# A change to a kernel

A Trainium2 kernel in raw Bass for eight cores. Each change is traced through the code before it is run; then its result is given, and at the end why.

## The inputs

From the reference program:

~~~python
D_MODEL = 1024
BATCH = 8
SEQ = 2048
DEPTH = 1
DEC_BATCH = 128
DEC_SEQ = 4
PAST_LEN = 16384
PAGE_SIZE = 128
D_MIX = D_MODEL
D_POOL = D_MIX // 2
D_CONV = D_MIX - D_POOL
POOL_WINDOWS = (2, 4, 8, 16)
N_POOL_GROUPS = len(POOL_WINDOWS)
POOL_GC = D_POOL // N_POOL_GROUPS
POOL_BUF = max(POOL_WINDOWS) - 1
N_CONV_HEADS = 8
CONV_HEAD_DIM = D_CONV // N_CONV_HEADS
CONV_W = 3
D_FF = 2816
D_IN_PROJ = D_POOL + 3 * D_CONV
RMS_EPS = 1e-6
kernel_name = 'hybrid_pool_shortconv_convffn_step'
def setup_inputs(seed: int = 0) -> dict:
    key = jax.random.key(seed)
    ks = jax.random.split(key, 24)
    f32 = jnp.float32
    nrm = lambda k, s, sc: jax.random.normal(k, s, f32) * sc
    return {
        'x_prompt': nrm(ks[0], (BATCH, SEQ, D_MODEL), 1.0),
        'x_sample': nrm(ks[1], (DEC_BATCH, DEC_SEQ, D_MODEL), 1.0),
        'state_pool': nrm(ks[2], (DEPTH, DEC_BATCH, POOL_BUF, D_POOL), 1.0),
        'state_conv': nrm(ks[3], (DEPTH, DEC_BATCH, CONV_W - 1, D_CONV), 1.0),
        'state_ffn': nrm(ks[4], (DEPTH, DEC_BATCH, CONV_W - 1, 2 * D_FF), 1.0),
        'c_prompt': nrm(ks[5], (BATCH, D_MODEL), 1.0),
        'c_sample': nrm(ks[6], (DEC_BATCH, D_MODEL), 1.0),
        'w_ada': nrm(ks[7], (DEPTH, D_MODEL, 6 * D_MODEL), 0.02),
        'b_ada': nrm(ks[8], (DEPTH, 6 * D_MODEL), 0.02),
        'g_pre_mix': 1.0 + nrm(ks[9], (DEPTH, D_MODEL), 0.05),
        'g_post_mix': 1.0 + nrm(ks[10], (DEPTH, D_MODEL), 0.05),
        'g_pre_ffn': 1.0 + nrm(ks[11], (DEPTH, D_MODEL), 0.05),
        'g_post_ffn': 1.0 + nrm(ks[12], (DEPTH, D_MODEL), 0.05),
        'w_in': nrm(ks[13], (DEPTH, D_MODEL, D_IN_PROJ), D_MODEL ** -0.5),
        'pool_w': nrm(ks[14], (DEPTH, N_POOL_GROUPS, POOL_GC, POOL_GC), POOL_GC ** -0.5),
        'pool_scale': 1.0 + nrm(ks[15], (DEPTH, D_POOL), 0.1),
        'conv_w': nrm(ks[16], (DEPTH, CONV_W, D_CONV), CONV_W ** -0.5),
        'w_out': nrm(ks[17], (DEPTH, D_MIX, D_MODEL), D_MIX ** -0.5),
        'ffn_w_up': nrm(ks[18], (DEPTH, D_MODEL, 2 * D_FF), D_MODEL ** -0.5),
        'ffn_conv_w': nrm(ks[19], (DEPTH, CONV_W, 2 * D_FF), CONV_W ** -0.5),
        'ffn_w_down': nrm(ks[20], (DEPTH, D_FF, D_MODEL), D_FF ** -0.5),
    }
~~~

## The kernel

This version passes the check below. Parts that the changes do not touch are left out, as marked.

~~~python
import numpy as np
from contextlib import ExitStack
import concourse.bass as bass
import concourse.mybir as mybir
from concourse.bass_utils import run_bass_kernel_spmd
F32 = mybir.dt.float32
BF16 = mybir.dt.bfloat16
AF = mybir.ActivationFunctionType
ALU = mybir.AluOpType
NCORES = 8
D = 1024
KC = 8
T = 2048
NS = 16
DS = 4
TS = NS * DS
# ... lines 17 to 21 left out
WIN = (2, 4, 8, 16)
PB = 15
NV = 196
V_GPRE = 0
V_GFFN = 8
V_BADA = 16
V_PSC = 48
# ... lines 29 to 34 left out
class Region:
# ... lines 36 to 40 left out
    def alias(self, olds):
        for o in olds:
            if o.w is not None:
                self.r.append(o.w)
            self.r.extend(o.r)
# ... lines 46 to 50 left out
class Op:
    __slots__ = ("eng", "fn", "deps", "order", "sig", "need", "dma", "sem", "n", "idx", "cost", "nbytes", "start", "fin")
# ... lines 53 to 59 left out
        self.eng = eng
# ... lines 61 to 67 left out
    def activation(self, out=None, in_=None, func=None, bias=None, scale=None, accum_out=None):
        self.us += 0.2 + 0.0008 * _free(in_) + (0.2 if accum_out is not None else 0.0) + (0.1 if scale is not None else 0.0)
# ... lines 70 to 79 left out
    def tensor_scalar(self, out, a, s1, s2, op0, op1=None):
        self._vec(out, 0.17, 0.0006)
# ... lines 82 to 93 left out
class Sched:
# ... lines 95 to 102 left out
        o.eng = eng
# ... lines 104 to 136 left out
    def op(self, eng, fn, reads=(), writes=(), deps=()):
        return self._mk(eng, fn, reads, writes, deps)
    def dma(self, eng, fn, sem, n, reads=(), writes=(), deps=()):
# ... lines 140 to 221 left out
    def emit(self, eng, e):
        waited = {}
        for o in self.ops[eng]:
# ... lines 225 to 229 left out
            for s, v in need.items():
                if waited.get(s, 0) < v:
# ... lines 232 to 247 left out
def mm_group(out_ap, lhs_list, rhs_list):
    def fn(e):
        n = len(lhs_list)
        inst = None
        for i in range(n):
            inst = e.matmul(out_ap, lhs_list[i], rhs_list[i], start=(i == 0), stop=(i == n - 1))
        return inst
    return fn
def mm_part(out_ap, lhs_list, rhs_list, first, last):
    def fn(e):
        n = len(lhs_list)
        inst = None
        for i in range(n):
            inst = e.matmul(out_ap, lhs_list[i], rhs_list[i], start=(first and i == 0), stop=(last and i == n - 1))
        return inst
    return fn
def tr_group(outs, ins, ident):
    def fn(e):
        inst = None
        for o, i in zip(outs, ins):
            inst = e.transpose(o, i, ident)
        return inst
    return fn
def build_program():
# ... lines 272 to 279 left out
    stp_d = din("st_pool", [128, 4 * NS * (PB + DS)])
# ... lines 281 to 286 left out
    pw_d = din("pool_w", [128, 512])
# ... lines 288 to 300 left out
    arena = es.enter_context(nc.sbuf_tensor("arena", [128, ARENA_BYTES // 2], BF16))
    cur = [0]
    place = {}
    def alloc(shape, dtype):
        esz = 4 if dtype == F32 else 2
        n = 1
        for s in shape[1:]:
            n *= s
        off = cur[0]
        cur[0] += (n * esz + 31) // 32 * 32
        assert cur[0] <= ARENA_BYTES, ("SBUF arena overflow", cur[0])
        ap = arena[:, off // 2: off // 2 + n * esz // 2]
        if dtype == F32:
            ap = ap.bitcast(F32)
        if len(shape) == 3:
            ap = ap.rearrange("p (a b) -> p a b", b=shape[2])
        elif len(shape) == 4:
            ap = ap.rearrange("p (a b c) -> p a b c", b=shape[2], c=shape[3])
        if shape[0] < 128:
            ap = ap[0:shape[0]]
        place[id(ap)] = (off, off + n * esz)
        return ap
    def overlap(lo, hi, olds):
        return [r for ap, regs in olds if place[id(ap)][0] < hi and lo < place[id(ap)][1] for r in regs]
    VECS = alloc([128, NV], F32)
    VD = alloc([128, 16], F32)
    CTS = alloc([128, KC, 18], F32)
    SC = alloc([128, KC, 18], BF16)
    G18 = alloc([18, D], F32)
    G1T = alloc([128, KC, 17], F32)
    S1T = alloc([128, KC, 17], F32)
# ... lines 332 to 335 left out
    INVC = alloc([128, 4, 16], F32)
# ... lines 337 to 350 left out
    TMP = alloc([128, D], F32)
    IDF = TMP[:, 0:128]
    h2a_off = cur[0]
    H2A = alloc([128, KC, 1024], BF16)
    end = cur[0]
    cur[0] = h2a_off
    ROWB1 = alloc([128, D], F32)
    ROWG1 = alloc([128, D], F32)
    assert cur[0] <= end
    cur[0] = end
    win_off = cur[0]
    WINP = alloc([128, KC, 512], BF16)
# ... lines 363 to 369 stand in the diff
    TT_ = [alloc([128, VW], F32) for _ in range(2)]
    SBW = NS * (PB + DS)
    TP = [alloc([128, SBW], F32) for _ in range(2)]
    QB = [alloc([128, 514], F32) for _ in range(4)]
    XC = alloc([128, 512], F32)
    ACC = alloc([128, 512], F32)
    VS = alloc([128, 4, NS, PB + DS], F32)
    QS = alloc([128, 4, NS, 2 + DS], F32)
    XCS = alloc([128, TS], F32)
    ACCS = alloc([128, TS], F32)
    XN1 = [alloc([128, D], BF16) for _ in range(4)]
    x_end = max(cur[0], x_off + 4 * 4096 + NPAIR * 2 * (1024 + TS))
# ... lines 382 to 386 left out
    PADA = [alloc([128, KC, 256], BF16) for _ in range(8)]
    assert cur[0] <= y_end
    cur[0] = y_end
    BYS = alloc([128, KC, TS], BF16)
    GT1P = alloc([128, D], F32)
    GT1S = alloc([128, D], F32)
    XN2 = [alloc([128, D], BF16) for _ in range(4)]
    p1_end = cur[0]
    XNS = QB[0].bitcast(BF16)[:, 0:D]
    G2COLS = 1024 + TS
# ... lines 397 to 401 left out
    TSB = [alloc([128, 4, TS], F32) for _ in range(2)]
# ... lines 403 to 421 left out
    PS = es.enter_context(nc.psum_tensor("ps", [128, 8, 512], F32))
    def psb(b):
        return PS[:, b, :].bitcast(BF16)
# ... lines 425 to 427 left out
    K = Sched()
    R = Region
    r_ps = [R("ps%d" % i) for i in range(8)]
# ... lines 431 to 436 left out
    r_tmp = R("tmp")
    r_vecs, r_vd, r_sc, r_idb, r_invc, r_eps = [R(n) for n in
                                                             ("vecs", "vd", "sc", "idb", "invc", "eps")]
    r_g1, r_s1, r_g2, r_s2 = R("g1"), R("s1"), R("g2"), R("s2")
    r_gt1, r_gt = R("gt1"), R("gt")
# ... lines 442 to 450 left out
    def release_xt(i):
        assert i not in xt_free
        xt_free.append(i)
# ... lines 454 to 477 left out
    def dma1(eng, out_ap, in_ap, reads=(), writes=(), sem=None, deps=()):
        return K.dma(eng, lambda e: [e.dma_start(out=out_ap, in_=in_ap)], sem if sem is not None else next_misc(), 1,
                     reads=reads, writes=writes, deps=deps)
    def flat(ap):
        return ap.rearrange("p k n -> p (k n)")
    def ring_load(src):
        i = ring_i[0] % RING_N
        ring_i[0] += 1
        dma1("pool", flat(RING[i]), src, writes=[r_ring[i]], sem=s_ring[i])
        return i
    def tile_rows(t):
        return (t * 128, 128) if t < 16 else (T, TS)
    ST_SS1, ST_RS1, ST_SSM, ST_RSM, ST_SS2, ST_RS2, ST_SSF, ST_RSF = range(8)
    r_stat = [[R("stat%d_%d" % (k, t)) for t in range(17)] for k in range(8)]
    def rms_act(src_ap, rows, k_ss, k_rs, t, src_regs, junk, r_junk):
        K.op("act", lambda e: e.activation(out=junk, in_=src_ap, func=AF.Square, accum_out=STAT[0:rows, k_ss, t:t + 1]),
             reads=src_regs, writes=[r_stat[k_ss][t], r_junk])
        K.op("act", lambda e: e.activation(out=STAT[0:rows, k_rs, t:t + 1], in_=STAT[0:rows, k_ss, t:t + 1],
                                           func=AF.Sqrt, bias=EPSB[0:rows, :], scale=1.0 / D),
# ... lines 497 to 500 left out
    def load_x(t, src_d, reads=(), deps=(), eng="sp"):
        r0, rows = tile_rows(t)
        xi = next_xt()
        dma1(eng, XT[xi][0:rows, :], src_d[r0:r0 + rows, :], reads=reads, writes=[r_xt[xi]], sem=s_xt[xi] if eng == "sp" else None, deps=deps)
        return xi
    dma1("sp", CTS, cT_d.rearrange("(kc p) s -> p kc s", p=128), writes=[r_sc])
    dma1("sp", IDF, ident_d, writes=[r_tmp])
    dma1("sp", VECS, vecs_d, writes=[r_vecs])
    r_poolw = R("poolw")
    r_win = [R("win%d" % i) for i in range(5)]
    r_wout = [R("wout%d" % i) for i in range(2)]
    r_xn1 = [R("xn1_%d" % i) for i in range(4)]
    r_xn2 = [R("xn2_%d" % i) for i in range(4)]
    r_xns = R("xns")
    xload = {}
    def h_load(t, eng="sp"):
        xload[t] = load_x(t, x_d, eng=eng)
    def h_buf(t):
        return (XN2[0], r_xn2[0]) if t == 16 else (XN1[t % 4], r_xn1[t % 4])
    def h_act(t):
        r0, rows = tile_rows(t)
        xi = xload[t]
        xn, r_xn = h_buf(t)
        rms_act(XT[xi][0:rows, :], rows, ST_SS1, ST_RS1, t, [r_xt[xi]], xn[0:rows, :], r_xn)
    def h_dve(t):
        r0, rows = tile_rows(t)
        xi = xload.pop(t)
        xn, r_xn = h_buf(t)
        rms_recip(rows, ST_RS1, t)
        if 8 <= t < 16:
            K.op("act", lambda e: e.activation(out=xn[0:rows, :], in_=XT[xi][0:rows, :], func=AF.Copy, scale=STAT[0:rows, ST_RS1, t:t + 1]),
                 reads=[r_xt[xi], r_stat[ST_RS1][t]], writes=[r_xn])
        else:
            K.op("dve", lambda e: e.tensor_scalar(xn[0:rows, :], XT[xi][0:rows, :], STAT[0:rows, ST_RS1, t:t + 1], None, ALU.mult),
                 reads=[r_xt[xi], r_stat[ST_RS1][t]], writes=[r_xn])
        release_xt(xi)
    for t in range(4):
        h_load(t)
    ada = {}
    r_pada = [R("pada%d" % i) for i in range(8)]
    def ada_src(vec, p):
        k = vec * 4 + p
        if vec < 2:
            return wada1_d[k * 128:(k + 1) * 128, :]
        return wada2_d[(k - 8) * 256:(k - 7) * 256, :].rearrange("(a q) n -> q a n", q=128)
    def ada_load(vec, p, deps=()):
        i = ada_i[0] % 2
# ... lines 548 to 564 stand in the diff
        for g, w in enumerate(WIN):
            for t in range(w - 1):
                inst = e.memset(INVC[:, g, t:t + 1], 1.0 / (t + 1))
            inst = e.memset(INVC[:, g, w - 1:16], 1.0 / w)
        return inst
    K.op("dve", _invc, writes=[r_invc])
    K.op("act", lambda e: e.activation(out=SC, in_=CTS, func=AF.Silu), reads=[r_sc], writes=[r_sc])
    K.op("dve", lambda e: e.tensor_copy(IDB, IDF), reads=[r_tmp], writes=[r_idb])
    def _vd(e):
        e.tensor_scalar(VD[:, 0:8], VECS[:, V_BADA + 8:V_BADA + 16], 1.0, None, ALU.add)
# ... lines 575 to 586 stand in the diff
    r_tp = [R("tp%d" % i) for i in range(2)]
    r_xc, r_acc, r_xcs, r_accs = R("xc"), R("acc"), R("xcs"), R("accs")
    r_vs = [R("vs%d" % i) for i in range(4)]
    r_qs = [R("qs%d" % i) for i in range(4)]
    r_rows1, r_rows2 = R("rows1"), R("rows2")
    r_hb = [[R("hb%d_%d" % (i, k)) for k in range(4)] for i in range(2)]
    r_hs = R("hs")
    r_by = [[R("by%d_%d" % (c, k)) for k in range(KC)] for c in range(4)]
    r_bys = [R("bys%d" % k) for k in range(KC)]
    def _z(e):
        inst = None
        for g in range(4):
            inst = e.memset(VB[g][:, 0:16], 0.0)
        for j in range(4):
            inst = e.memset(QB[j][:, 0:2], 0.0)
        for i in range(2):
            inst = e.memset(TP[i], 0.0)
        return inst
    K.op("pool", _z, writes=r_vb + r_qb + r_tp)
# ... lines 606 to 622 stand in the diff
        for kk in range(2):
            for tt in range(4):
                outs.append(psb(bank)[:, kk * 512 + tt * 128:kk * 512 + (tt + 1) * 128])
                ins.append(xns[tt][:, (2 * gi + kk) * 128:(2 * gi + kk + 1) * 128])
        K.op("pe", tr_group(outs, ins, IDB), reads=r_xns_ + [r_idb], writes=[r_ps[bank]])
    def h_ev(gi, bank, eng, GT, ST, r_mod, dst, c0, r_dst):
        def f(e):
            inst = None
            for kk in range(2):
                kc = 2 * gi + kk
                o_, i_ = dst[:, kc, c0:c0 + 512], psb(bank)[:, kk * 512:(kk + 1) * 512]
                if eng == "act":
                    inst = e.activation(out=o_, in_=i_, func=AF.Identity, bias=ST[:, kc, 0:1], scale=GT[:, kc, 0:1])
                else:
                    inst = e.tensor_scalar(o_, i_, GT[:, kc, 0:1], ST[:, kc, 0:1], ALU.mult, ALU.add)
            return inst
        K.op(eng, f, reads=[r_ps[bank]] + r_mod, writes=[r_dst])
    def samp_tr_ev(bank, xn, r_xn, GT, ST, r_mod, dst, c0, r_dst):
        K.op("pe", tr_group([psb(bank)[:, kc * 128:kc * 128 + TS] for kc in range(KC)],
                            [xn[0:TS, kc * 128:(kc + 1) * 128] for kc in range(KC)], IDB[0:TS, 0:TS]),
             reads=[r_xn, r_idb], writes=[r_ps[bank]])
        src = psb(bank).rearrange("p (k n) -> p k n", k=KC)[:, :, 0:TS].rearrange("p k (s r) -> p k s r", r=DS)
        o_ = dst[:, :, c0:c0 + TS].rearrange("p k (s r) -> p k s r", r=DS)
        chain(K, "dve", [lambda e: e.tensor_tensor(o_, src, GT[:, :, 1:17].unsqueeze(3).to_broadcast([128, KC, NS, DS]), ALU.mult),
                         lambda e: e.tensor_tensor(o_, o_, ST[:, :, 1:17].unsqueeze(3).to_broadcast([128, KC, NS, DS]), ALU.add)],
              [r_ps[bank]] + r_mod, [r_dst])
    def h_T(c, gi, bank, eng):
        h_tr(gi, bank, XN1, r_xn1)
        h_ev(gi, bank, eng, G1T, S1T, [r_g1, r_s1], HB[c % 2], 0, r_hb[c % 2][gi])
    def ada_piece(vec, p, bank, dst, r_dst, bcol, gcol):
        wt, r_wt = ada.pop((vec, p))
        def f(e):
            inst = None
            for q in range(2):
                for kc in range(KC):
                    inst = e.matmul(PS[:, bank, q * 18:(q + 1) * 18], wt[:, kc, q * 128:(q + 1) * 128], SC[:, kc, :],
                                    start=(kc == 0), stop=(kc == KC - 1))
            return inst
        op = K.op("pe", f, reads=[r_wt, r_sc], writes=[r_ps[bank]])
        src = PS[:, bank, 0:36].rearrange("p (q s) -> p q s", q=2)[:, :, 0:17]
        d = dst[:, 2 * p:2 * p + 2, :]
        b = (VD if gcol is not None else VECS)[:, bcol + 2 * p:bcol + 2 * p + 2].unsqueeze(2).to_broadcast([128, 2, 17])
        fns = [lambda e: e.tensor_tensor(d, src, b, ALU.add)]
        if gcol is not None:
            g_ = VECS[:, gcol + 2 * p:gcol + 2 * p + 2].unsqueeze(2).to_broadcast([128, 2, 17])
            fns.append(lambda e: e.tensor_tensor(d, d, g_, ALU.mult))
        chain(K, "dve", fns, [r_ps[bank], r_vd, r_vecs], [r_dst])
        return op
    def gate_piece(vec, p, bank, rowb, rowg, r_rows, dstP, dstS, r_dst):
        wt, r_wt = ada.pop((vec, p))
        sl = slice(p * 256, (p + 1) * 256)
        K.op("pe", mm_group(PS[0:18, bank, 0:256], [SC[:, kc, :] for kc in range(KC)], [wt[:, kc, :] for kc in range(KC)]),
             reads=[r_wt, r_sc], writes=[r_ps[bank]])
        chain(K, "dve", [lambda e: e.tensor_tensor(G18[:, sl], PS[0:18, bank, 0:256], rowb[0:18, sl], ALU.add),
                         lambda e: e.tensor_tensor(G18[:, sl], G18[:, sl], rowg[0:18, sl], ALU.mult)],
              [r_ps[bank], r_rows], [r_g18])
        if p == 3:
            scr = dout("scr%d" % vec, [18, D])
            r_scr = R("scr%d" % vec)
            out_ops.append(dma1("sp", scr, G18, reads=[r_g18], writes=[r_scr]))
# ... lines 683 to 700 stand in the diff
    def mm_seq(jobs):
        def f(e):
            inst = None
            for (o_, l_, r_, st, sp_) in jobs:
# ... lines 705 to 712 stand in the diff
                 writes=[r_wout[hb]])
# ... lines 714 to 737 stand in the diff
        for lev in range(g + 1, 0, -1):
            sh = 1 << (lev - 1)
            bounds.append((sh, max(cur_lo, sh)))
            cur_lo = max(cur_lo - sh, 0)
        bounds.reverse()
        srcb, rsrc = V, rV
        for n_, (sh, lo_) in enumerate(bounds):
            dstb, rdst = TT_[n_ % 2], r_tt[n_ % 2]
            K.op("dve", lambda e, dstb=dstb, srcb=srcb, lo_=lo_, sh=sh: e.tensor_tensor(
                dstb[:, lo_:528], srcb[:, lo_:528], srcb[:, lo_ - sh:528 - sh], ALU.add), reads=[rsrc], writes=[rdst])
            srcb, rsrc = dstb, rdst
        Sw, rSw = srcb, rsrc
        Dt, rD = BY[c % 3][:, g, :], r_by[c][g]
        fns = [lambda e: e.scalar_tensor_tensor(Dt, Sw[:, 16:528], 1.0 / w, V[:, 16:528], ALU.mult, ALU.subtract)]
        if c == 0:
# ... lines 753 to 761 stand in the diff
            vf = VS[:, g, :, :].rearrange("p s r -> p (s r)")
            ps3 = PS[:, sbank, 0:TS]
            K.op("act", lambda e: e.activation(out=v3[:, :, PB:PB + DS], in_=ps3.rearrange("p (s r) -> p s r", r=DS),
                                               func=AF.Copy), reads=[r_ps[sbank]], writes=[r_vs[g]])
            srcb, rsrc = vf, r_vs[g]
            for n_ in range(g + 1):
                sh = 1 << n_
                lo_ = sh
                dstb, rdst = TP[n_ % 2], r_tp[n_ % 2]
                K.op("dve", lambda e, dstb=dstb, srcb=srcb, lo_=lo_, sh=sh: e.tensor_tensor(
                    dstb[:, lo_:SBW], srcb[:, lo_:SBW], srcb[:, lo_ - sh:SBW - sh], ALU.add), reads=[rsrc], writes=[rdst])
                srcb, rsrc = dstb, rdst
            s3 = srcb.rearrange("p (s r) -> p s r", r=PB + DS)
# ... lines 775 to 781 stand in the diff
        for hb in range(2):
            op = K.op("pe", mm_group(PS[:, b + hb, :], [POOLW[:, g, :]], [WOUT[:, g, hb * 512:(hb + 1) * 512]]),
                      reads=[r_poolw, r_wout[0]], writes=[r_ps[b + hb]])
        K.op("act", lambda e: e.activation(out=WOUT[:, g, :], in_=PS[:, b:b + 2, :].rearrange("p a n -> p (a n)"), func=AF.Copy),
             reads=[r_ps[b], r_ps[b + 1]], writes=[r_wfold[g]])
    def V_item(c, j, samp):
        bx, bc, bb = 2, 3, 4
        sbank = misc_bank() if samp else None
        for n_, bk in enumerate((bx, bc, bb)):
            K.op("pe", mm_seq(proj(c, bk, WINJ[j], 128 * n_, sbank, 64 * n_)),
                 reads=[r_win[1 + j]] + r_hb[c % 2] + ([r_hs] if samp else []),
                 writes=[r_ps[bk]] + ([r_ps[sbank]] if samp else []))
        w0 = VECS[:, V_CW + 0 * 4 + j:V_CW + 0 * 4 + j + 1]
        w1 = VECS[:, V_CW + 1 * 4 + j:V_CW + 1 * 4 + j + 1]
        w2 = VECS[:, V_CW + 2 * 4 + j:V_CW + 2 * 4 + j + 1]
        Q, rQ = QB[j], r_qb[j]
        K.op("act", lambda e: e.activation(out=XC, in_=PS[:, bx, :], func=AF.Copy), reads=[r_ps[bx]], writes=[r_xc])
        K.op("dve", lambda e: e.tensor_tensor(Q[:, 2:514], PS[:, bc, :], XC, ALU.mult), reads=[r_ps[bc], r_xc], writes=[rQ])
        K.op("act", lambda e: e.activation(out=ACC, in_=Q[:, 2:514], func=AF.Copy, scale=w2), reads=[rQ, r_vecs], writes=[r_acc])
        K.op("dve", lambda e: e.scalar_tensor_tensor(ACC, Q[:, 1:513], w1, ACC, ALU.mult, ALU.add), reads=[rQ, r_vecs], writes=[r_acc])
        K.op("dve", lambda e: e.scalar_tensor_tensor(ACC, Q[:, 0:512], w0, ACC, ALU.mult, ALU.add), reads=[rQ, r_vecs], writes=[r_acc])
        K.op("dve", lambda e: e.tensor_tensor(BY[c % 3][:, 4 + j, :], ACC, PS[:, bb, :], ALU.mult),
             reads=[r_acc, r_ps[bb]], writes=[r_by[c][4 + j]])
        if c < 3:
            K.op("act", lambda e: e.activation(out=Q[:, 0:2], in_=Q[:, 512:514], func=AF.Copy), reads=[], writes=[rQ])
        else:
            K.op("pool", lambda e: e.tensor_copy(NPC[:, j, PB:PB + 2], Q[:, 512:514]), reads=[rQ], writes=[r_npc[4 + j]])
        if samp:
            sb = PS[:, sbank, 0:3 * TS]
            q3 = QS[:, j, :, :]
            a3 = ACCS.rearrange("p (s r) -> p s r", r=DS)
            K.op("act", lambda e: e.activation(out=XCS, in_=sb[:, 0:TS], func=AF.Copy), reads=[r_ps[sbank]], writes=[r_xcs])
            K.op("dve", lambda e: e.tensor_tensor(q3[:, :, 2:6], sb[:, TS:2 * TS].rearrange("p (s r) -> p s r", r=DS),
                                                  XCS.rearrange("p (s r) -> p s r", r=DS), ALU.mult),
                 reads=[r_ps[sbank], r_xcs], writes=[r_qs[j]])
            K.op("act", lambda e: e.activation(out=a3, in_=q3[:, :, 2:2 + DS], func=AF.Copy, scale=w2),
                 reads=[r_qs[j], r_vecs], writes=[r_accs])
            chain(K, "dve", [
                lambda e: e.scalar_tensor_tensor(a3, q3[:, :, 1:1 + DS], w1, a3, ALU.mult, ALU.add),
                lambda e: e.scalar_tensor_tensor(a3, q3[:, :, 0:DS], w0, a3, ALU.mult, ALU.add)], [r_qs[j], r_vecs], [r_accs])
            K.op("dve", lambda e: e.tensor_tensor(BYS[:, 4 + j, :], ACCS, sb[:, 2 * TS:3 * TS], ALU.mult),
                 reads=[r_accs, r_ps[sbank]], writes=[r_bys[4 + j]])
# ... lines 824 to 827 left out
    def post_b1(t, b, xi, k_ss, k_rs, GTt, r_gtt, final):
        r0, rows = tile_rows(t)
        psv = PS[0:rows, b:b + 2, :].rearrange("p a n -> p (a n)")
        rms_act(psv, rows, k_ss, k_rs, t, [r_ps[b], r_ps[b + 1]], TMP[0:rows, :], r_tmp)
        rms_recip(rows, k_rs, t)
        K.op("dve", lambda e: e.scalar_tensor_tensor(TMP[0:rows, :], psv, STAT[0:rows, k_rs, t:t + 1], GTt[0:rows, :],
                                                     ALU.mult, ALU.mult),
             reads=[r_ps[b], r_ps[b + 1], r_stat[k_rs][t], r_gtt], writes=[r_tmp])
        K.op("dve",
             lambda e: e.tensor_tensor(XT[xi][0:rows, :], TMP[0:rows, :], XT[xi][0:rows, :], ALU.add),
             reads=[r_tmp], writes=[r_xt[xi]])
        return dma1("sp", y_d[r0:r0 + rows, :], XT[xi][0:rows, :], reads=[r_xt[xi]], writes=[r_yd[t]], sem=s_o_xt[xi])
    def O_mm(t, b):
        r0, rows = tile_rows(t)
        if t == 16:
            lhs = [BYS[:, kc, :] for kc in range(KC)]
            rr = r_bys
        else:
            lhs = [BY[(t // 4) % 3][:, kc, (t % 4) * 128:(t % 4 + 1) * 128] for kc in range(KC)]
            rr = r_by[t // 4]
        for hb in range(2):
            K.op("pe", mm_group(PS[0:rows, b + hb, :], lhs, [WOUT[:, kc, hb * 512:(hb + 1) * 512] for kc in range(KC)]),
                 reads=rr + r_wfold + [r_wout[1]], writes=[r_ps[b + hb]])
        GTt = GT1S if t == 16 else GT1P
        post_b1(t, b, oload[t], ST_SSM, ST_RSM, GTt, r_gt1, False)
    def b2_buf(t):
        return (XNS, r_xns) if t == 16 else (XN2[t % 4], r_xn2[t % 4])
# ... lines 855 to 858 left out
        rms_act(XT[xi][0:rows, :], rows, ST_SS2, ST_RS2, t, [r_xt[xi]], xn[0:rows, :], r_xn)
    def b2_dve(t):
        r0, rows = tile_rows(t)
        xi = oload.pop(t)
        xn, r_xn = b2_buf(t)
        rms_recip(rows, ST_RS2, t)
        K.op("dve", lambda e: e.tensor_scalar(xn[0:rows, :], XT[xi][0:rows, :], STAT[0:rows, ST_RS2, t:t + 1], None, ALU.mult),
             reads=[r_xt[xi], r_stat[ST_RS2][t]], writes=[r_xn])
        release_xt(xi)
    r_h2 = [[R("h2_%d_%d" % (c, k)) for k in range(4)] for c in range(4)]
    r_h2s = R("h2s")
    def h2_T(c, gi, bank, eng):
# ... lines 871 to 877 stand in the diff
            h2_T(c, gi, misc_bank(), "act" if gi < 3 else "dve")
    def o_tile(t, b):
        O_load(t)
        O_mm(t, b)
    def b2(t):
        b2_act(t)
        b2_dve(t)
# ... lines 885 to 936 stand in the diff
                    ada_piece(4, k, misc_bank(), G2T, r_g2, 8, V_GFFN)
                else:
                    ada_piece(3, k - 4, misc_bank(), S2T, r_s2, V_BADA + 16, None)
                if k < 6:
                    ada_load(*((4, k + 2) if k < 2 else (3, k - 2)))
        if n == 8:
            for t in (14, 15):
                h_load(t)
    p1x = ([(HB[i], r_hb[i]) for i in range(2)] + [(HS, [r_hs]), (POOLW, [r_poolw])] +
           [(ap, [rr]) for aps, rs in ((VB, r_vb), (TT_, r_tt), (TP, r_tp), (QB, r_qb), (XN1, r_xn1)) for ap, rr in zip(aps, rs)] +
           [(XC, [r_xc]), (ACC, [r_acc]), (XCS, [r_xcs]), (ACCS, [r_accs]), (VS, r_vs), (QS, r_qs)])
    for rr in [r for c in (2, 3) for r in r_h2[c]] + [r_h2s, r_gt]:
        rr.alias(r_win)
    r_xns.alias(r_qb[0:1] + r_qb[1:2])
    gate2 = [lambda p=p: gate_piece(5, p, 6 + p % 2, ROWB2, ROWG2, r_rows2, GTP, GTS, r_gt) for p in range(4)]
    ffn_wi = {}
    def ffn_load(gi, i):
        if i < NPAIR and (gi, i) not in ffn_wi:
            ffn_wi[(gi, i)] = ring_load(wup_d[i * 128:(i + 1) * 128, :])
    def state_out():
        out_ops.append(dma1("sp", nps_d, VS.rearrange("p a b c -> p (a b c)"), reads=r_vs, deps=[last_p]))
        out_ops.append(dma1("sp", ncs_d, QS.rearrange("p a b c -> p (a b c)"), reads=r_qs, deps=[last_p]))
        out_ops.append(dma1("sp", npc_d, flat(NPC), reads=r_npc))
# ... lines 960 to 966 left out
    p1x.append((QB[0], [r_xns]))
    for ap, rr in zip(TB2, r_t2):
        rr.alias(overlap(place[id(ap)][0], place[id(ap)][1], p1x))
    def g_alias(i):
# ... lines 971 to 974 left out
        r_g[i].alias(regs)
        r_gs[i // 2].alias(regs)
    for rr in r_usb + r_tsb:
        rr.alias(r_win)
# ... lines 979 to 984 left out
    p1y = ([(WOUT, r_wout + r_wfold), (BY[0], r_by[0] + r_by[3]), (BY[1], r_by[1]), (BYS, r_bys), (GT1P, [r_gt1]), (GT1S, [r_gt1])] +
           [(ap, [rr]) for ap, rr in zip(XN2, r_xn2)])
    def load_wdn(q):
        lo = place[id(WDN)][0] + q * 4 * D
        r_wdn[q].alias(overlap(lo, lo + 4 * D, p1y))
        dma1("pool", flat(WDN[:, 2 * q:2 * q + 2, :]), wdn_d[:, 2 * q * D:(2 * q + 2) * D], writes=[r_wdn[q]])
    def fw_of(kk, c):
        return VECS[:, V_FW + kk * NCH + c:V_FW + kk * NCH + c + 1]
    def corr_compute():
        w0 = VECS[:, V_FW:V_FW + NCH]
        w1 = VECS[:, V_FW + NCH:V_FW + 2 * NCH]
        tmp = TSB[0].rearrange("p c n -> p (c n)")[:, 0:NCH]
        h0, h1 = HALO[:, :, 0], HALO[:, :, 1]
        K.op("pool", lambda e: e.tensor_tensor(CORR[:, :, 1], h1, w0, ALU.mult), reads=r_halo + [r_vecs], writes=[r_corr])
        K.op("pool", lambda e: e.tensor_tensor(CORR[:, :, 0], h0, w0, ALU.mult), reads=r_halo + [r_vecs], writes=[r_corr])
        K.op("pool", lambda e: e.tensor_tensor(tmp, h1, w1, ALU.mult), reads=r_halo + [r_vecs], writes=[r_tsb[0]])
# ... lines 1001 to 1006 left out
    def ffn_group(gi, hook):
        samp = (gi == 1)
        Hx = H2B if samp else H2A
        h2r = [r for c in (2 * gi, 2 * gi + 1) for r in r_h2[c]] + ([r_h2s] if samp else [])
        fix = []
        def chunk(i, ab):
# ... lines 1013 to 1015 left out
            wi = ffn_wi[(gi, i)]
            b0 = next_pair()
            bs = 6 + pb % 2
            psv = PS[:, b0:b0 + 2, :].rearrange("p a n -> p (a n)")
            psx = PS[:, bs, q * TS:(q + 1) * TS]
            jobs = []
            for kc in range(KC):
# ... lines 1023 to 1302 left out
    return tuple(np.ascontiguousarray(a.astype(np.float32)) for a in (y_p, y_s, npp, ncp, nfp, nps, ncs, nfs))
~~~

## The check

Each version is built for the chip and then run in the instruction-level simulator with its race detector on. The run must end, and the outputs must be finite and agree with the reference within bounds. A version can fail by a data race, a semaphore race, a deadlock, NaN or inf, wrong values, a read of memory that it has not written, or a refusal by the build. The simulator fills memory that was never written with NaN and refuses most reads of bytes that still belong to an earlier tile.

## Change 1, to the kernel above

~~~diff
--- before.py
+++ after.py
@@ -363,7 +363,7 @@
     WINJ = [alloc([128, KC, 384], BF16) for _ in range(4)]
     x_off = cur[0]
     HB = [alloc([128, KC, 512], BF16) for _ in range(2)]
-    HS = alloc([128, KC, TS], BF16)
+    HS = alloc([128, KC, TS + 16], BF16)
     POOLW = alloc([128, 4, 128], BF16)
     VW = 528
     VB = [alloc([128, VW], F32) for _ in range(4)]
@@ -548,17 +548,19 @@
         ada_i[0] += 1
         dma1("pool", RING[i].rearrange("p (a k) n -> p a (k n)", k=4), ada_src(vec, p), writes=[r_ring[i]], sem=s_ring[i], deps=deps)
         ada[(vec, p)] = (RING[i], r_ring[i])
-    for v, vec in enumerate((1, 0)):
+    for p in range(4):
+        ada[(1, p)] = (PADA[4 + p], r_pada[4 + p])
+        ada[(0, p)] = (PADA[p], r_pada[p])
+    def pada_load(vec):
         for p in range(4):
-            dma1("pool", flat(PADA[v * 4 + p]), ada_src(vec, p), writes=[r_pada[v * 4 + p]])
-            ada[(vec, p)] = (PADA[v * 4 + p], r_pada[v * 4 + p])
+            ap, rr = ada[(vec, p)]
+            dma1("pool", flat(ap), ada_src(vec, p), writes=[rr])
+    pada_load(1)
     dma1("pool", flat(WINP), winp_d, writes=[r_win[0]])
     PWF = TMP[:, 128:128 + 512]
     r_pwf = R("pwf")
-    dma1("pool", PWF, pw_d, writes=[r_pwf])
     def winj_load(j):
         dma1("pool", flat(WINJ[j]), winj_d[j * 128:(j + 1) * 128, :], writes=[r_win[1 + j]])
-    winj_load(0)
     K.op("dve", lambda e: e.memset(EPSB, EPS), writes=[r_eps])
     def _invc(e):
         inst = None
@@ -575,12 +577,6 @@
         return e.tensor_scalar(VD[:, 8:16], VECS[:, V_BADA + 24:V_BADA + 32], 1.0, None, ALU.add)
     K.op("dve", _vd, reads=[r_vecs], writes=[r_vd])
     r_g18 = R("g18")
-    def _pw(e):
-        inst = None
-        for g in range(4):
-            inst = e.tensor_scalar(POOLW[:, g, :], PWF[:, g * 128:(g + 1) * 128], VECS[:, V_PSC + g:V_PSC + g + 1], None, ALU.mult)
-        return inst
-    K.op("dve", _pw, reads=[r_pwf, r_tmp, r_vecs], writes=[r_poolw])
     r_vb = [R("vb%d" % i) for i in range(4)]
     r_qb = [R("qb%d" % i) for i in range(4)]
     r_tt = [R("tt%d" % i) for i in range(2)]
@@ -606,17 +602,13 @@
     for t in range(4):
         h_act(t)
         h_dve(t)
-    h_load(16)
-    h_act(16)
-    h_dve(16)
-    winj_load(1)
-    h_load(4, "pool")
-    h_load(5, "pool")
-    winj_load(2)
-    h_load(6, "pool")
-    h_load(7, "pool")
-    winj_load(3)
-    dma1("pool", VS.rearrange("p a b c -> p (a b c)"), stp_d, writes=r_vs)
+    for t in range(4, 8):
+        h_load(t, "pool")
+    pada_load(0)
+    winj_load(0)
+    dma1("pool", PWF, pw_d, writes=[r_pwf])
+    for j in range(1, 4):
+        winj_load(j)
     dma1("pool", QS.rearrange("p a b c -> p (a b c)"), stc_d, writes=r_qs)
     def h_tr(gi, bank, xns, r_xns_):
         outs, ins = [], []
@@ -683,18 +675,20 @@
             K.dma("sp", lambda e: [e.dma_start(out=dstP, in_=scr[0:1, :].to_broadcast([128, D]))] +
                   [e.dma_start(out=dstS[r:TS:DS, :], in_=scr[1:1 + NS, :]) for r in range(DS)], next_misc(), 1 + DS,
                   reads=[r_scr], writes=[r_dst])
-    start_banks = [6, 7, 0, 1]
-    for gi in range(4):
-        h_tr(gi, start_banks[gi], XN1, r_xn1)
-    for p in range(4):
-        ada_piece(1, p, 4 + p % 2, G1T, r_g1, 0, V_GPRE)
-    for p in range(4):
-        ada_piece(0, p, 4 + p % 2, S1T, r_s1, V_BADA, None)
-    for gi in range(4):
-        h_ev(gi, start_banks[gi], ("act", "dve")[gi % 2], G1T, S1T, [r_g1, r_s1], HB[0], 0, r_hb[0][gi])
-    samp_tr_ev(2, XN2[0], r_xn2[0], G1T, S1T, [r_g1, r_s1], HS, 0, r_hs)
+    def h_ev0(gi, bank, eng, dst, r_dst):
+        def f(e):
+            inst = None
+            for kk in range(2):
+                kc = 2 * gi + kk
+                o_, i_ = dst[:, kc, 0:512], psb(bank)[:, kk * 512:(kk + 1) * 512]
+                if eng == "act":
+                    inst = e.activation(out=o_, in_=i_, func=AF.Copy, scale=G1T[:, kc, 0:1])
+                else:
+                    inst = e.tensor_scalar(o_, i_, G1T[:, kc, 0:1], None, ALU.mult)
+            return inst
+        K.op(eng, f, reads=[r_ps[bank], r_g1], writes=[r_dst])
     misc_b = [0]
-    misc_set = [[6, 7, 1]]
+    misc_set = [[6, 7, 0, 1]]
     def misc_bank():
         misc_b[0] += 1
         return misc_set[0][misc_b[0] % len(misc_set[0])]
@@ -705,8 +699,10 @@
                 inst = e.matmul(o_, l_, r_, start=st, stop=sp_)
             return inst
         return f
-    for rr in r_wout + [r for c in range(2) for r in r_by[c]]:
-        rr.alias(r_pada)
+    for rr in r_wout:
+        rr.alias(r_pada[0:4])
+    for rr in [r for c in range(2) for r in r_by[c]]:
+        rr.alias(r_pada[4:8])
     def wout_load():
         for hb in range(2):
             dma1("pool", WOUT[:, 4 * hb:4 * hb + 4, :], wout_d[4 * hb * 128:(4 * hb + 4) * 128, :].rearrange("(k q) n -> q k n", q=128),
@@ -714,24 +710,34 @@
         K.dma("pool", lambda e: [e.dma_start(out=ROWB1[0:18, :], in_=rows_d[0:1, :].to_broadcast([18, D])),
                                  e.dma_start(out=ROWG1[0:18, :], in_=rows_d[1:2, :].to_broadcast([18, D]))], next_misc(), 2,
               writes=[r_rows1])
-    def proj(c, bank, wt, col0, sbank, scol):
+    def proj(c, bank, wt, col0, sbank, scol, ns=TS):
         jobs = []
         for kc in range(KC):
             w = wt[:, kc, col0:col0 + 128]
             jobs.append((PS[:, bank, :], w, HB[c % 2][:, kc, :], kc == 0, kc == KC - 1))
             if sbank is not None:
-                jobs.append((PS[:, sbank, scol:scol + TS], w, HS[:, kc, :], kc == 0, kc == KC - 1))
+                jobs.append((PS[:, sbank, scol:scol + ns], w, HS[:, kc, 0:ns], kc == 0, kc == KC - 1))
         return jobs
     p_n = [0]
     def P_item(c, g, samp):
+        op, sbank = P_mm(c, g, samp)
+        P_win(c, g, samp, sbank)
+        return op
+    def P_mm(c, g, samp):
         w = WIN[g]
         p_n[0] += 1
-        BP = 0 if p_n[0] <= 6 and p_n[0] % 2 == 0 else 5
+        BP = 2 if p_n[0] <= 8 and p_n[0] % 2 == 0 else 5
         sbank = misc_bank() if samp else None
-        op = K.op("pe", mm_seq(proj(c, BP, WINP, g * 128, sbank, 0)), reads=[r_win[0]] + r_hb[c % 2] + ([r_hs] if samp else []),
+        op = K.op("pe", mm_seq(proj(c, BP, WINP, g * 128, sbank, 0, TS + 16)), reads=[r_win[0]] + r_hb[c % 2] + ([r_hs] if samp else []),
                   writes=[r_ps[BP]] + ([r_ps[sbank]] if samp else []))
         V, rV = VB[g], r_vb[g]
+        if samp:
+            K.op("act", lambda e: e.activation(out=V[:, 0:16], in_=PS[:, sbank, TS:TS + 16], func=AF.Copy), reads=[r_ps[sbank]], writes=[rV])
         K.op("act", lambda e: e.activation(out=V[:, 16:528], in_=PS[:, BP, :], func=AF.Copy), reads=[r_ps[BP]], writes=[rV])
+        return op, sbank
+    def P_win(c, g, samp, sbank):
+        w = WIN[g]
+        V, rV = VB[g], r_vb[g]
         bounds = []
         cur_lo = 16
         scur = 0
@@ -753,9 +759,9 @@
             fns.append(lambda e: e.tensor_tensor(Sw[:, 16:32], Sw[:, 16:32], INVC[:, g, :], ALU.mult))
             fns.append(lambda e: e.tensor_tensor(Dt[:, 0:16], Sw[:, 16:32], V[:, 16:32], ALU.subtract))
         chain(K, "dve", fns, [rSw, rV, r_invc], [rD, rSw])
-        if c < 3:
+        if c in (0, 2):
             K.op("act", lambda e: e.activation(out=V[:, 1:16], in_=V[:, 513:528], func=AF.Copy), reads=[], writes=[rV])
-        else:
+        elif c == 3:
             K.op("pool", lambda e: e.tensor_copy(NPC[:, g, 0:PB], V[:, 513:528]), reads=[rV], writes=[r_npc[g]])
         if samp:
             v3 = VS[:, g, :, :]
@@ -775,7 +781,6 @@
             K.op("dve", lambda e: e.scalar_tensor_tensor(BYS[:, g, :].rearrange("p (s r) -> p s r", r=DS), s3[:, :, PB:PB + DS],
                                                          1.0 / w, v3[:, :, PB:PB + DS], ALU.mult, ALU.subtract),
                  reads=[rsrc, r_vs[g]], writes=[r_bys[g]])
-        return op
     r_wfold = [R("wfold%d" % g) for g in range(4)]
     def wfold(g):
         b = 0 if g % 2 == 0 else 6
@@ -871,7 +876,6 @@
         h_tr(gi, bank, XN2, r_xn2)
         dst, c0 = (H2A if c < 2 else H2B), (c % 2) * 512
         h_ev(gi, bank, eng, G2T, S2T, [r_g2, r_s2], dst, c0, r_h2[c][gi])
-    gate1 = [lambda p=p: gate_piece(2, p, p % 2, ROWB1, ROWG1, r_rows1, GT1P, GT1S, r_gt1) for p in range(4)]
     H2Areg = [r_h2[c][k] for c in range(2) for k in range(4)]
     def h2_all(c):
         for gi in range(4):
@@ -885,52 +889,93 @@
     later = {}
     def at(n, f):
         later.setdefault(n, []).append(f)
+    raw_banks = [6, 7, 0, 1]
+    for gi in range(4):
+        h_tr(gi, raw_banks[gi], XN1, r_xn1)
+    for p in range(4):
+        ada_piece(1, p, 4 + p % 2, G1T, r_g1, 0, V_GPRE)
+    for gi in range(4):
+        h_ev0(gi, raw_banks[gi], ("act", "dve")[gi % 2], HB[0], r_hb[0][gi])
+    for g in range(4):
+        P_mm(0, g, False)
+    for t in range(4, 8):
+        h_act(t)
+        h_dve(t)
+    for gi in range(4):
+        h_tr(gi, 3 + gi % 2, XN1, r_xn1)
+        h_ev0(gi, 3 + gi % 2, "act", HB[1], r_hb[1][gi])
+    h_load(16)
+    h_act(16)
+    h_dve(16)
+    for p in range(4):
+        ada_piece(0, p, 3 + p % 2, S1T, r_s1, V_BADA, None)
+    for g in range(4):
+        P_win(0, g, False, None)
+        P_mm(1, g, False)
+    for gi in range(4):
+        h_ev(gi, raw_banks[gi], ("act", "dve")[gi % 2], G1T, S1T, [r_g1, r_s1], HB[0], 0, r_hb[0][gi])
+    for gi in range(4):
+        h_T(1, gi, misc_bank(), ("act", "dve")[gi % 2])
+    samp_tr_ev(misc_bank(), XN2[0], r_xn2[0], G1T, S1T, [r_g1, r_s1], HS, 0, r_hs)
+    K.op("act", lambda e: e.activation(out=HS[:, :, TS:TS + 16], in_=HB[1][:, :, 496:512], func=AF.Copy), reads=r_hb[1], writes=[r_hs])
+    def _pw(e):
+        inst = None
+        for g in range(4):
+            inst = e.tensor_scalar(POOLW[:, g, :], PWF[:, g * 128:(g + 1) * 128], VECS[:, V_PSC + g:V_PSC + g + 1], None, ALU.mult)
+        return inst
+    K.op("dve", _pw, reads=[r_pwf, r_tmp, r_vecs], writes=[r_poolw])
+    for t in range(8, 12):
+        h_load(t, "pool")
+    wout_load()
+    for p in range(2):
+        ada_load(2, p)
+    for k, (c, j) in enumerate(((0, 0), (1, 0), (0, 1), (1, 1), (0, 2), (0, 3), (1, 2), (1, 3))):
+        if k == 6:
+            for gi in range(4):
+                h_T(2, gi, misc_bank(), "act" if gi < 3 else "dve")
+        V_item(c, j, c == 1)
+        if k < 4:
+            P_win(1, k, False, None)
+        if k in (2, 3):
+            for t in (8, 9) if k == 2 else (10, 11):
+                h_act(t)
+                h_dve(t)
+    for p in range(4):
+        gate_piece(2, p, misc_bank(), ROWB1, ROWG1, r_rows1, GT1P, GT1S, r_gt1)
+        if p < 2:
+            ada_load(2, p + 2)
+        else:
+            ada_load(4, p - 2)
+        if p == 1:
+            for t in (12, 13):
+                h_load(t, "pool")
+    dma1("pool", VS.rearrange("p a b c -> p (a b c)"), stp_d, writes=r_vs)
+    for g in range(4):
+        wfold(g)
+    misc_set[0] = [6, 7]
     LAG = 8
-    for n in range(16):
+    for n in range(8, 16):
         c, s = n // 4, n % 4
-        samp = (c == 1)
-        if n == 6:
-            misc_set[0] = [6, 7]
-        if 0 <= n - LAG:
-            o_tile(n - LAG, 0)
+        samp = (c == 2)
+        o_tile(n - LAG, 0)
         if n == LAG + 5:
             for rr in H2Areg:
                 rr.alias([r_rows1])
             h2_all(0)
         if 0 <= n - LAG - 1:
             b2(n - LAG - 1)
-        if c < 3:
-            for t in ({1: [0, 1], 2: [2, 3]} if c == 0 else {0: [0, 1], 1: [2, 3]}).get(s, []):
-                t = 4 * (c + 1) + t
+        if n in (8, 9):
+            for t in ((12, 13) if n == 8 else (14, 15)):
                 h_act(t)
                 h_dve(t)
-        if n == 2:
-            for t in range(8, 12):
-                h_load(t, "pool")
-            wout_load()
-            for p in range(2):
-                ada_load(2, p)
-        if n == 6:
-            for t in (12, 13):
-                h_load(t, "pool")
-        if c < 3 and s == (3 if c == 0 else 2):
+        if n == 10:
             for gi in range(4):
-                h_T(c + 1, gi, misc_bank(), "act" if gi < 3 else "dve")
+                h_T(3, gi, misc_bank(), "act" if gi < 3 else "dve")
         if n == 12:
             for rr in r_by[3]:
                 rr.alias(r_by[0])
         last_p = P_item(c, s, samp)
-        V_item(c, s, samp)
-        if n == 7:
-            for g in range(4):
-                wfold(g)
-        if n in (6, 7):
-            for p in (2 * (n - 6), 2 * (n - 6) + 1):
-                gate1[p]()
-                if p < 2:
-                    ada_load(2, p + 2)
-                else:
-                    ada_load(4, p - 2)
+        V_item(c, s, False)
         if 9 <= n < 13:
             for k in (2 * (n - 9), 2 * (n - 9) + 1):
                 if k < 4:
~~~

### Trace

1. The hunks in order.
   - `HS` grows from 64 to 80 columns (+256 B).
   - Vector 1 of the ada weights moves to `PADA[4..7]` and vector 0 to `PADA[0..3]`. `pada_load(0)` is issued later. The loads of `PWF`, `WINJ` and `VS` move, and `_pw` moves.
   - Tiles 4-7 load on pool before `pada_load(0)`. Tile 16 loads later.
   - The start block (transposes, eight `ada_piece`, `h_ev`, sample evacuation) is removed. `h_ev0` is new. `misc_set` becomes 6, 7, 0, 1.
   - The aliases of `r_wout` and `r_by` are split over `r_pada[0:4]` and `r_pada[4:8]`.
   - `proj` takes `ns`. `P_item` splits into `P_mm` and `P_win`. The carry runs for c 0 and 2 only, and `V[:, 0:16]` comes from extra matmul columns.
   - The first eight loop trips become straight-line code. The loop starts at 8, with samples at c == 2 for P and c == 1 for V.

2. Algebra of the unshifted input. `h_ev0` writes G·x without S, so raw V lacks a per-channel constant. The pool output is mean minus value. For c = 0, `INVC` divides by t+1 over the valid columns and `V[:, 0:16]` is zero from `_z`, so the constant cancels. For c = 1 the carry `V[:, 1:16] = V[:, 513:528]` is raw too, so it cancels again. Chunk 2 uses shifted data, so its history must be shifted: `HS[:, :, 64:80]` takes `HB[1][:, :, 496:512]` after `h_T(1, ...)`, and `P_mm` copies sbank columns 64:80 to `V[:, 0:16]`. These are positions -16 to -1, as needed. `NPC` reads V at c == 3, which is shifted. The values agree.

3. PSUM banks at the start. Raw transposes sit in 6, 7, 0, 1 until the second evacuation. In between, `ada_piece(1)` uses 4 and 5, `P_mm` 5 and 2 (p_n 1 to 8), chunk 1's transposes 3 and 4, and `ada_piece(0)` 3 and 4. No `misc_bank()` call falls in that stretch. Nothing overwrites the held banks. In `P_mm` with samples the two interleaved groups lie in different banks (5, and 6 or 7), so one group's start flag does not clear the other's bits. An 80-column output fits a bank.

4. `HB` and `XN1` reuse. `HB[0]` raw is read by four `P_mm(0, g)`, then rewritten shifted under `r_hb[0][gi]`. `HB[1]` raw is read by `P_mm(1, g)` and rewritten by `h_T(1, ...)`, whose source `XN1` still holds tiles 4-7. At k = 6 `h_T(2)` overwrites `HB[0]`. The c = 0 V items were k = 0, 2, 4, 5, so all are emitted. At n = 10 `HB[1]` is rewritten after k = 7 and after the `HS` copy. Regions carry these edges.

5. Carries. V for group g: `P_win(0, g)` reads V and writes the carry, then `P_mm(1, g)` writes columns 16:528 under `rV`. `P_win(1, k)` is emitted before `P_item(2, k)`. For Q, (0, j) comes before (1, j) for each j, then n = 8 and 12. These hold.

6. `PWF`, `VS`, ring. `_pw` is emitted after the `PWF` load and before the first `post_b1` writes `TMP`. `VS` is loaded before n = 8, its first use. The ring takes (2,0), (2,1), (2,2), (2,3), (4,0), (4,1) with each `ada_load` after the piece that frees its slot. `r_rows1` is aliased into `H2Areg` at n = 13, after its readers. The engines of the new operations are ScalarE and VectorE on SBUF or PSUM reads, all legal.

7. The aliases onto `PADA`. Who reads `PADA`, and are those readers known when the alias is taken? `alias` is immediate: `self.r.append(o.w)` and `self.r.extend(o.r)` copy what exists at that moment. In the old code the eight `ada_piece` calls stood above `rr.alias(r_pada)`, so their matmuls were in `o.r`. In the new code the calls stand far below, after `raw_banks`. At `rr.alias(r_pada[0:4])` only the load DMAs exist as `o.w`, and `o.r` is empty. The dependency of `WOUT` and `BY` writes on the ada matmuls is gone from the records.

8. Does something else order `BY`? `P_win(0, g)` writes `BY[0]`. It needs V, which needs `P_mm(0)`, which needs `h_ev0`, which reads `r_g1`, written after all four `ada_piece(1, p)` matmuls. That chain covers `PADA[4..7]`. With vector 1 placed there, `BY` is safe if `WOUT` occupies `PADA[0..3]`. The lines that place `WOUT` and `BY` are left out; the sizes (16 KiB against four times 4 KiB) and the new split agree with that placing.

9. Does something else order `WOUT`? `wout_load()` is a pool DMA with `writes=[r_wout[hb]]` and no `deps`. Its recorded predecessors are the loads of `PADA[0..3]`. The readers are the matmuls of `ada_piece(0, p)` on `wt[:, kc, ...]`. Ahead of it on the pool queue stand `pada_load(0)`, the `WINJ`, `PWF` and `QS` loads and `h_load(8..11)`. The last four wait for readers of freed XT buffers, that is `h_act`/`h_dve` of tiles up to 7, or 16. All of these are emitted before `ada_piece(0, 0)`, and none reads `S1T` or depends on its matmuls. VectorE reaching `h_dve(16)` says nothing about later PE matmuls.

10. Could a PE wait supply the order the other way? The matmuls wait for the `PADA` load and for banks 3 and 4, not for `WOUT`. In the region records the two sides share only the load as an ancestor. The Trainium skill's DMA page says the ordering an author has is a semaphore wait before issuing, and no such wait is derived here. The scheduler's body is left out, so a favourable queue order by accident cannot be excluded, but no printed line gives one. The DMA probably lands late behind 2 MB of x tiles, so the values might survive. The access pair is still unordered.

11. Remaining places. XT slots: tiles 8-11 are taken after 4-7 and 16 are released, and 12 and 13 after 8-11. No wait runs backwards, so no deadlock shows. The +256 B sits in the x region, whose `x_end` takes a maximum; the total is not formable.

12. Weighing. The algebra, banks and carries hold. The one fault is that the alias is now taken before the readers of `PADA[0..3]` exist, leaving the `WOUT` DMA write unordered with the vector-0 ada matmuls. The forecast is a data race in SBUF. Any wrong values would come after it.

Verdict before the run: it fails with a data race (chance of passing: 22 in 100).

### Result

The version failed with a data race.

~~~text
RaceCondition: Single-core race (core 0)
READ(arena) without proper synchronization with prior op WRITE(arena) that updates misc27 to 16, but this READ only waited on misc27 >= 0. The prior op is SDMA packets on SWDGE queue 0 (qPoolDynamic) engines 0,1,2,3,4,5,6,7,8,9,10,11,12,13,14,15 (#23 on engine 0).
Prior Instruction I-7087 :  PL DMACopy out=[dt.bfloat16@arena_set+80224:[[105984, 128], [1024, 4], [1, 1024]]] in=[dt.float32@w_out_set:[[1024, 128], [131072, 4], [1, 1024]]] queue=qPoolDynamic mode=Copy oob_is_err=True cce_op=AluOpType.bypass single_packet=False ant_dge_precooked=False  update:S[misc27]+=16
Current Instruction I-223 :  PE Matmult out=[dt.float32@ps_set+1536:[[4096, 128], [1, 18]]] in=[dt.bfloat16@arena_set+720:[[105984, 128], [1, 18]], dt.bfloat16@arena_set+80224:[[105984, 128], [1, 128]]] start_tensor_calc=True stop_tensor_calc=False tile_size=(128, 128) tile_position=(0, 0) 
~~~

## Trying a fix

Steps 7 and 9 found it. I-7087, counted on misc27, is `wout_load()` writing `WOUT[:, 0:4, :]` at arena+80224. I-223 reads 80224 into ps_set+1536, bank 3: `ada_piece(0, 0)` on `PADA[0]`. Both aliases must follow the ada matmuls.

~~~diff
--- before.py
+++ after.py
@@ -700,8 +700,4 @@
             return inst
         return f
-    for rr in r_wout:
-        rr.alias(r_pada[0:4])
-    for rr in [r for c in range(2) for r in r_by[c]]:
-        rr.alias(r_pada[4:8])
     def wout_load():
         for hb in range(2):
@@ -910,4 +906,8 @@
     for p in range(4):
         ada_piece(0, p, 3 + p % 2, S1T, r_s1, V_BADA, None)
+    for rr in r_wout:
+        rr.alias(r_pada[0:4])
+    for rr in [r for c in range(2) for r in r_by[c]]:
+        rr.alias(r_pada[4:8])
     for g in range(4):
         P_win(0, g, False, None)
~~~

The aliases now copy the matmul readers of all eight `PADA` buffers, and stand before `P_win(0, g)` and `wout_load()`, the first writers of `BY` and `WOUT`. The pool wait points back to matmuls whose loads are emitted earlier, so no cycle appears. No bytes or buffers are added. The remaining risk is a second race or a value error behind the first report, since left-out scheduler and placement lines cannot be checked. Chance of passing: 82 in 100.

The patched version passed the check.

The pass confirms that the race is gone and that no second fault stood behind it under this check; the patched version was not run on a chip. The patch cures the fault and keeps the whole change. The `WOUT` load may no longer overlap the vector-0 matmuls, and that overlap was the race itself. "Both aliases must follow the ada matmuls" is too strong for `BY`: the chain of step 8 already orders its writes after the vector-1 matmuls.

## Why change 1 failed

`alias` copies only what a region holds when it is called: `self.r.append(o.w)` and `self.r.extend(o.r)`. The rule comes from these lines of the kernel. Before the change, `rr.alias(r_pada)` stood below all eight `ada_piece` calls, so their matmuls were already in `o.r`.

A chip could be harmed too, depending on timing. If the `WOUT` write lands first, `w_out` data is multiplied as ada weights and spoils `S1T`.

The trace in hindsight. The forecast was right, by the real cause. Step 7 decided it, and step 9 found no other order for `WOUT`. Step 10's guess "The DMA probably lands late behind 2 MB of x tiles" is not borne out by the message, which does not show when the transfer lands: in the simulated run it has the `w_out` write as the prior op and the matmul as the current one. Its 2 MB figure itself is right, four tiles of 128 × 1024 × 4 B.

Step 8's placing of `WOUT` over `PADA[0..3]` rested on left-out lines, and the shared address settles it for `PADA[0]`. Step 9 took emission order as pool queue order with the scheduler's body left out. Step 11's XT slots rest on left-out lines. The patched version keeps the algebra, banks and carries of steps 2 to 5, and it passes.

To carry over. When readers of a buffer are moved later in code that builds dependencies by copying region records, check that each `alias` call onto the reused bytes still comes after every one of those readers and before the first write that overwrites them, or that another chain of waits orders that write after the readers.
